# A change to a kernel

A Trainium2 kernel in Tile. Each change is traced through the code before it is run; then its result is given, and at the end why.

## The inputs

From the reference program:

~~~python
D_MODEL = 1024
BATCH = 1
SEQ = 256
DEPTH = 2
CTX_LEN = 256
GRID_W = 64
HEAD_DIM = 64
BRANCH_W = D_MODEL // 2
N_BRANCH = 4
NA_HEADS = BRANCH_W // HEAD_DIM
NA_WIN_H = 8
NA_WIN_W = 16
ROPE_THETA = 10000.0
ROPE_AXIS_DIM = HEAD_DIM // 2
ROPE_FREQS = ROPE_AXIS_DIM // 2
FNET_GROUPS = 4
FNET_GROUP_W = BRANCH_W // FNET_GROUPS
GMLP_CHUNK = 128
GMLP_GROUPS = 8
GMLP_GROUP_W = BRANCH_W // GMLP_GROUPS
HGRN_HEADS = 8
HGRN_DK = BRANCH_W // HGRN_HEADS
HGRN_DV = BRANCH_W // HGRN_HEADS
HGRN_CHUNK = 64
EPS = 1e-6
F_FLOOR = 1e-30
NEG_INF = -1e30
F32 = jnp.float32
IN_NAMES = ('a_q', 'a_k', 'a_v', 'a_g', 'b_x', 'b_g', 'c_u', 'c_v', 'c_g',
            'd_q', 'd_f_fwd', 'd_f_bwd', 'd_i', 'd_g', 'gate_0', 'gate_1', 'gate_2', 'gate_3')
IN_SIZES = (BRANCH_W,) * 14 + (D_MODEL,) * N_BRANCH
IN_W = 14 * BRANCH_W + N_BRANCH * D_MODEL
kernel_name = 'hybrid_gated_branch_flow_block'
_drawn_inputs = setup_inputs
def setup_inputs(seed: int = 0) -> dict:
    key = jax.random.key(seed)
    ks = jax.random.split(key, 18)
    def nrm(k, shape, scale):
        return jax.random.normal(k, shape, F32) * scale
    return {
        'x': nrm(ks[0], (BATCH, SEQ, D_MODEL), 1.0),
        'c': nrm(ks[1], (BATCH, D_MODEL), 1.0),
        'ctx': nrm(ks[2], (BATCH, CTX_LEN, D_MODEL), 1.0),
        'c_ctx': nrm(ks[3], (D_MODEL,), 1.0),
        'w_ada': nrm(ks[4], (DEPTH, D_MODEL, 3 * D_MODEL), D_MODEL ** -0.5),
        'b_ada': nrm(ks[5], (DEPTH, 3 * D_MODEL), 0.02),
        'g_pre': 1.0 + nrm(ks[6], (DEPTH, D_MODEL), 0.02),
        'g_post': 1.0 + nrm(ks[7], (DEPTH, D_MODEL), 0.02),
        'w_in': nrm(ks[8], (DEPTH, D_MODEL, IN_W), D_MODEL ** -0.5),
        'na_rpb': nrm(ks[9], (DEPTH, NA_HEADS, 2 * NA_WIN_H - 1, 2 * NA_WIN_W - 1), 0.5),
        'fnet_w': nrm(ks[10], (DEPTH, FNET_GROUPS, FNET_GROUP_W, FNET_GROUP_W), FNET_GROUP_W ** -0.5),
        'gmlp_norm_g': 1.0 + nrm(ks[11], (DEPTH, BRANCH_W), 0.02),
        'gmlp_ws': nrm(ks[12], (DEPTH, GMLP_GROUPS, GMLP_CHUNK, GMLP_CHUNK), GMLP_CHUNK ** -0.5),
        'gmlp_bs': 1.0 + nrm(ks[13], (DEPTH, GMLP_GROUPS, GMLP_CHUNK), 0.02),
        'hgrn_lb_logits': nrm(ks[14], (DEPTH, 2, BRANCH_W), 0.5),
        'hgrn_norm_g': 1.0 + nrm(ks[15], (DEPTH, BRANCH_W), 0.02),
        'w_branch': nrm(ks[16], (DEPTH, N_BRANCH, BRANCH_W, D_MODEL), BRANCH_W ** -0.5),
        'w_out': nrm(ks[17], (DEPTH, D_MODEL, D_MODEL), D_MODEL ** -0.5),
    }
def setup_inputs(seed=0):
    import zlib
    import numpy as np
    out = dict(_drawn_inputs(seed))
    spreads = {}
    factors = {'g_post': 3.794,
     'gmlp_norm_g': 22.497,
     'gmlp_bs': 22.401,
     'hgrn_norm_g': 29.742,
     'na_rpb': 8.0}
    for name, (base, spread) in spreads.items():
        noise = np.random.default_rng([zlib.crc32(name.encode()), seed]).standard_normal(out[name].shape)
        drawn = base * np.exp(spread * noise) if base else spread * noise
        out[name] = jnp.asarray(drawn.astype(out[name].dtype))
    for name, factor in factors.items():
        out[name] = (out[name] * factor).astype(out[name].dtype)
    return out
~~~

## The kernel

This version passes the check below. Parts that the changes do not touch are left out, as marked.

~~~python
import heapq
from contextlib import ExitStack
import numpy as np
import concourse.bass as bass
import concourse.tile as tile
from concourse import mybir
from concourse._compat import with_exitstack
F32 = mybir.dt.float32
F32R = mybir.dt.float32r
BF16 = mybir.dt.bfloat16
I32 = mybir.dt.int32
U8 = mybir.dt.uint8
AF = mybir.ActivationFunctionType
ALU = mybir.AluOpType
AX = mybir.AxisListType
D = 1024
NK = 8
EPS = 1e-6
NLEV = 6
NSLOT = 16
NFIRST = 5
AHEAD = 1
LATEM = 6
EARLYW = (6,)
NAMES = ['a_q', 'a_k', 'a_v', 'a_g', 'b_x', 'b_g', 'c_u', 'c_v', 'c_g', 'd_q', 'd_f_fwd', 'd_f_bwd', 'd_i', 'd_g']
TGROUPS = ['a_v', 'c_v', 'd_i']
MGROUPS = [n for n in NAMES if n not in TGROUPS]
def V(ap, off, dims):
    part = list(ap.ap)[0]
    return bass.AP(tensor=ap.tensor, offset=ap.offset + off, ap=[list(part)] + [list(d) for d in dims])
def bc(ap, n):
    dims = [list(d) for d in list(ap.ap)]
    return bass.AP(tensor=ap.tensor, offset=ap.offset, ap=dims + [[0, n]])
class Clock:
    PARTS = 256
    def __init__(self, nc):
        self.nc = nc
        self.pe = self.act = self.dve = self.pool = self.sp = self.dma = 0.0
        self.ready = 0.0
        self.mode, self.table = (128, 128), None
        self.written, self.read, self.rings, self.last, self.over = {}, {}, {}, {}, set()
        self.port = dict(dve=0.0, pool=0.0)
    def places(self, ap):
        if ap.tensor.name not in self.rings:
            return []
        (step, np_), *dims = [list(d) for d in ap.ap]
        first, free = divmod(ap.offset, step) if step else (0, ap.offset)
        low = free + sum(min(0, s * (n - 1)) for s, n in dims)
        high = free + sum(max(0, s * (n - 1)) for s, n in dims)
        g = self.rings[ap.tensor.name][1]
        return [(ap.tensor.name, h, i) for h in range(first // 64, (first + np_ - 1) // 64 + 1)
                for i in range(low // g, high // g + 1)]
    def tile(self, ring, bufs, name, psum):
        held = self.rings.setdefault(ring, [])
        free = 0.0
        if len(held) >= bufs:
            free = self.last.get(held.pop(self.first(held)), 0.0)
        held.append(name)
        self.rings[name] = (free, 512 if psum else self.PARTS)
    def first(self, held):
        over = [i for i, name in enumerate(held) if name in self.over]
        return min(over, key=lambda i: self.last.get(held[i], 0.0)) if over else 0
    def free(self, place):
        ring, bufs = place
        held = self.rings.get(ring, [])
        return self.last.get(held[self.first(held)], 0.0) if len(held) >= bufs else 0.0
    def when(self, ins, outs, own):
        t = 0.0
# ... lines 69 to 81 left out
    def done(self, ins, outs, own, t):
        for ap in ins:
            for k in self.places(ap):
                self.read.setdefault(k, {})[own] = t
                self.last[k[0]] = t
        for ap in outs:
            for k in self.places(ap):
                self.written[k] = t, own
                self.read.pop(k, None)
                self.last[k[0]] = t
    def product(self, out, lhsT, rhs, cost):
        mode = tuple(32 if n <= 32 else 64 if n <= 64 else 128 for n in (lhsT.shape[0], lhsT.free_size()))
        t = self.when([(lhsT, 0.1), (rhs, 0.0)], [out], "pe")
        if mode != self.mode:
            self.pe += 0.23 if mode == (128, 128) else 0.09
            self.mode = mode
        self.pe = max(self.pe, t) + cost / 1000
        self.done([lhsT, rhs], [out], "pe", self.pe + 0.16)
        self.ready = max(self.ready, self.pe + 0.16)
    def matmul(self, out, lhsT, rhs, **kw):
        self.nc.tensor.matmul(out, lhsT=lhsT, rhs=rhs, **kw)
        n, m = rhs.free_size(), lhsT.free_size()
        if lhsT.dtype == F32R:
            c = n / 2.4 + 13.5
        else:
            both = (4 if m <= 32 else 2 if m <= 64 else 1) * (2 if lhsT.shape[0] <= 64 else 1)
            c = 2 * max(2 * n / 2.4 / both, 110 if both == 1 else 20 if both == 4 and m > 32 else 30 if both == 2 else 10)
        self.product(out, lhsT, rhs, c)
    def transpose(self, out, in_, identity):
        self.nc.tensor.transpose(out, in_, identity)
        self.product(out, in_, identity, 110)
class Eng:
    OUT = ("out", "accum_out")
    def __init__(self, clock, eng, name):
        self._c, self._e, self._n = clock, eng, name
    def __getattr__(self, op):
        f = getattr(self._e, op)
        def call(*a, **k):
# ... lines 120 to 124 left out
            ins = [x for what, x in aps if what not in self.OUT] + (outs if op == "copy_predicated" else [])
            psum = any(x.tensor.name in c.rings and c.rings[x.tensor.name][1] == 512 for x in ins)
            out = outs[0]
            n = max(x.free_size() for x in ins + outs[:1])
# ... lines 129 to 135 left out
            if me == "act":
                t = 0.83 * n + 95 + (90 if "accum_out" in k else 0)
                func = k.get("func", a[2] if len(a) > 2 else None)
                if func in (AF.Sigmoid, AF.Exp) and func != c.table:
                    c.table, t = func, t + 1290
            elif me == "pool":
                t = (2.16 if op == "tensor_tensor" else 1.2) * n + 190
            else:
                fast = op in ("tensor_scalar", "tensor_copy") and not psum
                t = (0.53 if fast else 1.045) * n + 66 + (80 if "accum_out" in k else 0)
            start = max(getattr(c, me), c.when([(x, 0) for x in ins], outs, me))
            two = not psum and (len(ins) > 1 and ins[1].free_size() > 1 or me == "dve" and fast)
            if two and me in c.port and op != "copy_predicated":
                start = max(start, max(v for k, v in c.port.items() if k != me))
                c.port[me] = start + t / 1000
# ... lines 151 to 155 left out
class Tiles:
    def __init__(self, clock, pool, bufs, psum=False, known=True):
        self.c, self.p, self.bufs, self.psum, self.known = clock, pool, bufs, psum, known
    def tile(self, shape, dt, name, tag=None, bufs=None):
        t = self.p.tile(shape, dt, name=name, **({"tag": tag} if tag else {}), **({"bufs": bufs} if bufs else {}))
        own = t[tuple(slice(None) for _ in shape)].tensor.name
        self.c.tile((id(self), tag if self.known else own), bufs or self.bufs, own, self.psum)
        return t
class Order:
    LAG, NEAR, BUSY, RAWS = 0.1, 0.3, 0.6, 3
    def __init__(self, clock, dma, prepare):
        self.c, self.dma, self.prepare = clock, dma, prepare
        self.heap, self.n, self.open = [], 0, set()
        self.units, self.raw, self.ready = [], [], {}
        self.flight = {"w": 0, "v": 0, "s": 0, "a": 0}
        self.room = {"w": 4, "v": 1, "s": 1, "a": 3}
    def spawn(self, name, gen):
        self.open.add(name)
        heapq.heappush(self.heap, (self.c.ready + self.LAG, self.n, name, gen))
        self.n += 1
    def step(self):
# ... lines 177 to 179 left out
        try:
            next(gen)
        except StopIteration:
            self.open.discard(name)
# ... lines 184 to 188 left out
    def tick(self):
        self.load()
        while self.heap and self.heap[0][0] <= self.c.pe:
            self.step()
            self.load()
    def need(self, *names):
        for name in names:
            while any(o == name or o.startswith(name + ".") for o in self.open):
                self.step()
                self.load()
    def load(self, force=False):
        keep = self.c.ready
        while self.transfer(force) or any(self.advance(item, force) for item in self.raw):
            if force:
                break
        self.c.ready = keep
    def transfer(self, force):
        if not self.units or len(self.raw) >= self.RAWS:
            return False
        u = self.units[0]
        if not force and u["kind"] in "wv" and self.c.free(self.place) > self.c.pe + self.NEAR:
            return False
        self.units.pop(0)
        self.raw.append(dict(u=u, raw=self.dma(u), gen=None, ask=None))
        return True
    def advance(self, item, force):
# ... lines 215 to 223 left out
        eng, at = item["ask"]
        if not force and eng and (getattr(c, eng) > c.pe + self.BUSY or at() > max(c.pe, getattr(c, eng)) + self.NEAR):
            return False
        try:
            item["ask"] = next(item["gen"])
        except StopIteration as e:
            self.ready[u["key"]] = e.value
            self.raw.remove(item)
            self.c.over.add(item["raw"].tensor.name)
        return True
    def take(self, key):
        while key not in self.ready:
            n = len(self.raw) + len(self.units), [id(i["ask"]) for i in self.raw]
            self.load(True)
            assert n != (len(self.raw) + len(self.units), [id(i["ask"]) for i in self.raw]), key
        return self.ready.pop(key)
    def release(self, kind="w"):
        self.flight[kind] -= 1
    def run(self, tasks):
        for t in tasks:
            self.c.ready = self.c.pe
            for what in t:
                if what is not None:
                    self.need(*what)
                self.c.ready = self.c.pe
                self.tick()
        while self.heap:
            self.step()
@with_exitstack
def block(ctx: ExitStack, tc: tile.TileContext, a: dict, out: bass.AP):
    nc = tc.nc
    ck = Clock(nc)
    def pool(name, bufs, known=True, **kw):
        return Tiles(ck, ctx.enter_context(tc.tile_pool(name=name, bufs=bufs, **kw)), bufs, "space" in kw, known)
    cst = pool("cst", 1, False)
    res = pool("res", 1, False)
    wp = pool("wp", 4)
    slot = pool("slot", NSLOT, False)
# ... lines 262 to 265 left out
    PS = bass.MemoryType.PSUM
    pp = pool("pp", 3, space=PS)
    psm = pool("psm", 3, space=PS)
    phg = pool("phg", 1, space=PS)
    mm, transpose = ck.matmul, ck.transpose
    act, dve, gps = Eng(ck, nc.scalar, "act"), Eng(ck, nc.vector, "dve"), Eng(ck, nc.gpsimd, "pool")
    sync = Eng(ck, nc.sync, "sp")
    def ps_big(name):
        return pp.tile([128, 512], F32, name=name, tag="pp")
    def ps_sm(name):
        return psm.tile([128, 512], F32, name=name, tag="sm")
    def ps_hg(name):
        return phg.tile([128, 2, 512], F32, name=name, tag="hg")
    def big(shape, name, dt=F32):
        return slot.tile(shape, dt, name=name, tag="slot")
    def bigs(n, width, name, dt=F32, tags=None):
        per = n // len(tags) if tags else 1024 // width
        tiles = {}
        def at(i):
            if i // per not in tiles:
                shape, key = [128, min(per, n), width], f"{name}_{i // per}"
                tiles[i // per] = hg.tile(shape, dt, name=key, tag=tags[i // per]) if tags else big(shape, key, dt)
            return tiles[i // per][:, i % per, :]
        return at
    def const(key, shape, dt=F32):
        t = cst.tile(shape, dt, name="c_" + key)
        sync.dma_start(t, a[key])
        return t
    def rsqrt(v, shape, name):
        seed = sml.tile(shape, I32, name=name + "_i", tag="nwi")
        dve.tensor_scalar(out=seed, in0=v.bitcast(I32), scalar1=1, scalar2=None, op0=ALU.logical_shift_right)
        dve.tensor_scalar(out=seed, in0=seed, scalar1=-1.0, scalar2=float(0x5F3759DF), op0=ALU.mult, op1=ALU.add)
        y = sml.tile(shape, F32, name=name + "_y", tag="nwy")
        t = sml.tile(shape, F32, name=name + "_t", tag="nwt")
        src = seed.bitcast(F32)
        for i in range(3):
            if i:
                dve.scalar_tensor_tensor(out=t, in0=v, scalar=0.25 ** i, in1=src, op0=ALU.mult, op1=ALU.mult)
            else:
                dve.tensor_tensor(out=t, in0=src, in1=v, op=ALU.mult)
            dve.tensor_tensor(out=t, in0=t, in1=src, op=ALU.mult)
            dve.scalar_tensor_tensor(out=y, in0=t, scalar=-3.0, in1=src, op0=ALU.add, op1=ALU.mult)
            src = y
        return y
    def split(hi, lo, x, eng=None):
        act.activation(hi, x, AF.Copy)
        (eng or dve).tensor_tensor(out=lo, in0=x, in1=hi.bitcast(F32), op=ALU.subtract)
    cBox = []
    def dma(u):
        n = u["src"].free_size() * u["src"].shape[0] // 128
        if u["kind"] == "a":
            raw = big([128, n], u["key"])
        else:
            raw = wp.tile([128, n], F32, name=u["key"], tag="raw", bufs=3)
        sync.dma_start(raw, u["src"])
        return raw
    def prepare(u, raw):
        landed = lambda: ck.when([(raw, 0)], [], None)
        if u["kind"] == "v":
            for s in u["streams"]:
                yield "dve", landed
                junk = t2k.tile([128, 1024], BF16, name=u["key"] + "j", tag="t2k")
# ... lines 328 to 334 left out
        if u["kind"] == "s":
            nth = [key for key, _ in first].index(u["key"])
            if nth == NFIRST - 1:
                hl = hg.tile([128, 2, n], F32R, name=u["key"] + "hl", tag="Q")
                hi, lo = hl[:, 0, :], hl[:, 1, :]
            elif nth == NFIRST - 2:
                hi, lo = (hg.tile([128, n], F32R, name=u["key"] + x, tag=tag) for x, tag in (("h", "Sd"), ("l", "gs")))
            else:
                hi, lo = big([128, n], u["key"] + "h", F32R), big([128, n], u["key"] + "l", F32R)
        else:
            hi = wp.tile([128, n], F32R, name=u["key"] + "h", tag="whi", bufs=4)
            lo = wp.tile([128, n], F32R, name=u["key"] + "l", tag="wlo", bufs=4)
        yield "act", lambda: ck.when([(raw, 0)], [hi], "act")
        act.activation(hi, raw, AF.Copy)
        yield "dve", lambda: ck.when([(raw, 0), (hi, 0)], [lo], "dve")
        dve.tensor_tensor(out=lo, in0=raw, in1=hi.bitcast(F32), op=ALU.subtract)
        return hi, lo
    od = Order(ck, dma, prepare)
    od.place = (id(wp), "raw"), 3
    def unit(key, src, kind="w", **kw):
        od.units.append(dict(key=key, src=src.rearrange("p k c -> p (k c)"), kind=kind, **kw))
        return key
    hhi = res.tile([128, NK, 512], F32R, name="hhi")
    hlo = res.tile([128, NK, 512], F32R, name="hlo")
    def proj(ps, w, cols):
        hi, lo = w
        for k in range(NK):
            s = slice(k * 128, k * 128 + 128)
            mm(ps, lhsT=hi[:, s], rhs=hlo[:, k, cols], start=k == 0, stop=False)
            mm(ps, lhsT=lo[:, s], rhs=hhi[:, k, cols], start=False, stop=False)
            mm(ps, lhsT=hi[:, s], rhs=hhi[:, k, cols], start=False, stop=k == NK - 1)
            if k < NK - 1:
                yield
    scA = cst.tile([128, 2, 8], F32, name="scA")
    shB = cst.tile([128, 2, 8], F32, name="shB")
    def set_mod(l, sh, sc):
        for s in range(2):
            dve.tensor_tensor(out=shB[:, s, :], in0=sh[:, :, s], in1=bada[:, l, 0:8], op=ALU.add)
            dve.tensor_tensor(out=scA[:, s, :], in0=sc[:, :, s], in1=bada[:, l, 8:16], op=ALU.add)
            dve.scalar_tensor_tensor(out=scA[:, s, :], in0=scA[:, s, :], scalar=1.0, in1=gpre[:, l, :],
                                     op0=ALU.add, op1=ALU.mult)
    def cond_rows():
        cB = bigs(2, D, "cB")
        for s in range(2):
            sync.dma_start(cB(s), a["crow"][:, s, :].to_broadcast([128, D]))
            sg = big([128, D], "cBs")
            act.activation(sg, cB(s), AF.Sigmoid)
            dve.tensor_tensor(out=cB(s), in0=cB(s), in1=sg, op=ALU.mult)
        return cB
    def sum_rows(acc, name):
        ps = ps_sm(name + "ss")
        for t in range(acc.free_size() // 128):
            for j in range(0, 128, 32):
                mm(ps[j:j + 32, t:t + 1], lhsT=acc[:, t * 128 + j:t * 128 + j + 32], rhs=ones, start=True, stop=True)
        return ps
    def rms_rows(ps, nt, name):
        v = sml.tile([128, nt], F32, name=name + "v", tag="ss")
        dve.tensor_scalar(out=v, in0=ps[:, 0:nt], scalar1=1.0 / D, scalar2=EPS, op0=ALU.mult, op1=ALU.add)
        r = rsqrt(v, [128, nt], name)
        yield
        R = ps_sm(name + "R")[:, 0:nt * 128]
        for t in range(nt):
            mm(R[:, t * 128:t * 128 + 128], lhsT=r[:, t:t + 1].to_broadcast([128, 128]), rhs=eye8, start=True, stop=True)
        return R
    def residual(s, x, O, acc, name):
        over4 = lambda R: V(R, 0, [[0, 4], [1, 256]])
        R = yield from rms_rows(sum_rows(acc, name + "o"), 2, name + "o")
        for q in range(2):
            dve.tensor_tensor(out=O[q], in0=O[q], in1=over4(R), op=ALU.mult)
            dve.tensor_tensor(out=x[q], in0=x[q], in1=O[q], op=ALU.add)
            act.activation(O[q], x[q], AF.Square)
        dve.tensor_tensor(out=O[0], in0=O[0], in1=O[1], op=ALU.add)
        for n in (2, 1):
            dve.tensor_tensor(out=O[0][:, 0:n, :], in0=O[0][:, 0:n, :], in1=O[0][:, n:2 * n, :], op=ALU.add)
        yield
        R = yield from rms_rows(sum_rows(O[0][:, 0, :], name + "x"), 2, name + "x")
        for q in range(2):
            y = O[q]
            dve.tensor_tensor(out=y, in0=x[q], in1=over4(R), op=ALU.mult)
            for jj in range(4):
                scale_shift(4 * q + jj, s, y[:, jj, :])
    def scale_shift(k, s, y):
        cols = slice(s * 256, s * 256 + 256)
        act.activation(y, y, AF.Identity, scale=scA[:, s, k:k + 1], bias=shB[:, s, k:k + 1])
        split(hhi[:, k, cols], hlo[:, k, cols], y)
    cT = const("cT", [128, NK, 2])
    xF = [hg.tile([128, 4, 512], F32, name=f"xT{q}", tag=tag) for q, tag in enumerate("FK")]
    xT = [xF[q // 2][:, q % 2 * 2:q % 2 * 2 + 2, :] for q in range(4)]
    for q in range(4):
        sync.dma_start(xT[q], a["xT"][:, 2 * q:2 * q + 2].rearrange("p k s t -> p k (s t)"))
    eye = const("eye", [128, 128])
    bada = const("bada", [128, 2, 24])
    gpre = const("gpre", [128, 2, 8])
    sel = const("sel", [128, 2])
    bada1 = cst.tile([128, 8], F32, name="bada1")
    eye8 = cst.tile([128, 128], F32, name="eye8")
    gps.tensor_scalar(out=eye8, in0=eye, scalar1=-0.125, scalar2=None, op0=ALU.mult)
    ones = cst.tile([128, 1], F32, name="ones")
    gps.memset(ones, 1.0)
    def start(first, rest):
        cs = cst.tile([128, NK, 32], F32, name="cs")
        gps.memset(cs, 0.0)
        csig = cst.tile([128, NK, 2], F32, name="csig")
        act.activation(csig, cT, AF.Sigmoid)
        dve.tensor_tensor(out=cs[:, :, 0:2], in0=csig, in1=cT, op=ALU.mult)
        dve.tensor_scalar(out=bada1, in0=bada[:, 0, 8:16], scalar1=1.0, scalar2=None, op0=ALU.add)
        acc = big([128, 2, 512], "xacc")
        act.activation(acc, xT[0], AF.Square)
        for q in range(1, 4):
            sq = big([128, 2, 512], f"xq{q}")
            act.activation(sq, xT[q], AF.Square)
            dve.tensor_tensor(out=acc, in0=acc, in1=sq, op=ALU.add)
        dve.tensor_tensor(out=acc[:, 0, :], in0=acc[:, 0, :], in1=acc[:, 1, :], op=ALU.add)
        od.load()
        ss = sum_rows(acc[:, 0, :], "x0")
        def ada(j):
            ps = ps_sm(f"ada{j}")[:, 0:256]
            for half in range(2):
                w = od.take(f"wa{j}{half}")
                for k in range(4):
                    mm(ps[32 * k:32 * k + 32, :], lhsT=cs[:, 4 * half + k, :], rhs=w[:, k * 256:k * 256 + 256],
                       start=half == 0, stop=half == 1, skip_group_check=True)
                od.release("a")
                od.load()
            rows = t2k.tile([128, 256], F32, name=f"adarows{j}", tag="t1k", bufs=3)
            act.activation(rows, ps, AF.Copy)
            return rows
        rows = [ada(j) for j in range(AHEAD)]
        R = yield from rms_rows(ss, 4, "x0")
        places = [ps_big, ps_big, ps_big, ps_sm, ps_sm]
        gens = []
        def more(upto):
            for g in gens:
                while g[1] < upto:
                    next(g[0], None)
                    g[1] += 1
        for j in range(NK):
            dve.tensor_tensor(out=xT[j // 2][:, j % 2, :], in0=xT[j // 2][:, j % 2, :], in1=R, op=ALU.mult)
            if j + AHEAD < NK:
                rows.append(ada(j + AHEAD))
            tps = ps_hg(f"adaT{j}")[:, 0, :]
            for i in range(2):
                mm(tps[:, 2 * i:2 * i + 2], lhsT=rows[j][:, i * 128:i * 128 + 128], rhs=sel, start=True, stop=True)
            dve.tensor_scalar(out=shB[:, :, j], in0=tps[:, 0:2], scalar1=bada[:, 0, j:j + 1], scalar2=None, op0=ALU.add)
            dve.tensor_scalar(out=scA[:, :, j], in0=tps[:, 2:4], scalar1=bada1[:, j:j + 1], scalar2=gpre[:, 0, j:j + 1],
                              op0=ALU.add, op1=ALU.mult)
            for s in range(2):
                scale_shift(j, s, xT[j // 2][:, j % 2, s * 256:s * 256 + 256])
            if 1 <= j <= len(first):
                key, _ = first[j - 1]
                w = od.take(key)
                ps = places[j - 1]("first" + key)
                gens.append([proj(ps, w, slice(0, 512)), 0, ps])
            more(j)
        rest()
        for (gen, _, ps), (_, done) in zip(gens, first):
# ... lines 491 to 493 left out
    masks = cst.tile([128, NLEV, 64], U8, name="masks")
    biast = cst.tile([128, 5, 256], F32, name="biast")
    gps.memset(biast[:, 4, :], 0.0)
    lb1 = cst.tile([128, 8], F32, name="lb1")
    om1 = cst.tile([128, 8], F32, name="om1")
    gts = [cst.tile([128, 8, 2], F32, name=f"gt{l}") for l in range(2)]
    mod1 = cst.tile([128, 16, 2], F32, name="mod1")
    swap = [i ^ 16 for i in range(32)]
    def lower_bounds(lbl):
        lbt = sml.tile([128, 8], F32, name="lbt", bufs=1)
        lmx = sml.tile([128, 8], F32, name="lmx", bufs=1)
        le = sml.tile([128, 2, 8], F32, name="le", bufs=1)
        dve.tensor_tensor(out=lmx, in0=lbl[:, 0, :], in1=lbl[:, 1, :], op=ALU.max)
        for i in range(2):
            dve.tensor_tensor(out=le[:, i, :], in0=lbl[:, i, :], in1=lmx, op=ALU.subtract)
        act.activation(le, le, AF.Exp)
        dve.tensor_tensor(out=lbt, in0=le[:, 0, :], in1=le[:, 1, :], op=ALU.add)
# ... lines 511 to 513 left out
        dve.tensor_tensor(out=lb1, in0=le[:, 0, :], in1=le[:, 1, :], op=ALU.add)
        dve.tensor_tensor(out=lb1, in0=lb1, in1=le[:, 0, :], op=ALU.subtract)
        dve.tensor_scalar(out=lb1, in0=lb1, scalar1=0.0, scalar2=None, op0=ALU.max)
        dve.tensor_scalar(out=om1, in0=lb1, scalar1=-1.0, scalar2=1.0, op0=ALU.mult, op1=ALU.add)
    def layer(l, stream, first):
# ... lines 519 to 521 left out
        ns = nw // 2
        allc = slice(0, nQ)
        tasks = []
        hp = [slice(0, 64), slice(64, 128)]
        def munit(name, m):
            return unit(f"w{l}{name}{m}", a["win"][l, MGROUPS.index(name) * 4 + m])
        def task(f):
            tasks.append(f())
        def sig(ps, name):
            sg = t2k.tile([128, ps.free_size()], F32, name=name + "sg", tag="sg", bufs=2)
            act.activation(sg, ps, AF.Sigmoid)
            return sg
        def simple(key, name, done, cols=allc):
            if L0 and len(first) < NFIRST:
                od.units[-1]["kind"] = "s"
                first.append((key, done))
                return
            def f():
                w = od.take(key)
                ps = ps_big(name)[:, 0:cols.stop - cols.start]
                yield from proj(ps, w, cols)
                od.release()
                done(ps)
            task(f)
        hst = [{} for _ in range(2)]
        I = bigs(4, 512, f"I{l}")
        yDf = bigs(4, nQ, f"yD{l}")
        QT = ns * 512
        I_open = [True]
        def gate_done(m, d):
            def done(ps):
                st, j = hst[m // 2], m % 2
                if "F" not in st:
                    st["F"] = hg.tile([128, 2, 2, 2, 256], F32, name=f"F{l}{m}", tag="F")
                    st["K"] = hg.tile([128, 2, 2, 2, 256], F32, name=f"K{l}{m}", tag="K")
                F, K = st["F"][:, 1 - d, :, j, :], st["K"][:, d, :, j, :]
                ps = ps.rearrange("p (s t) -> p s t", s=2)
                act.activation(F, ps, AF.Sigmoid)
                act.activation(K, ps, AF.Sigmoid, scale=-1.0)
                if not L0:
                    c = slice(d * 4 + m, d * 4 + m + 1)
                    dve.tensor_scalar(out=F, in0=F, scalar1=om1[:, c], scalar2=lb1[:, c], op0=ALU.mult, op1=ALU.add)
                    dve.tensor_scalar(out=K, in0=K, scalar1=om1[:, c], scalar2=None, op0=ALU.mult)
                dve.tensor_scalar(out=F, in0=F, scalar1=1e-30, scalar2=None, op0=ALU.max)
            return done
        def query_done(m):
            def done(ps):
                st = hst[m // 2]
                if "Q" not in st:
                    st["Q"] = hg.tile([128, 2, ns, 2, 256], F32, name=f"Q{l}{m}", tag="Q")
                act.activation(st["Q"][:, 0, :, m % 2, :], ps.rearrange("p (s t) -> p s t", s=ns), AF.Copy)
                if m % 2:
                    K, Q = st["K"], st["Q"]
                    dve.tensor_tensor(out=V(Q, QT, [[1, QT]]), in0=V(K, 0, [[1, QT]]), in1=V(K, 1024, [[1, QT]]), op=ALU.add)
            return done
        def dgate_done(m):
            def done(ps):
                st = hst[m // 2]
                sg = sig(ps, f"dg{l}{m}")
                if "gs" not in st:
                    st["gs"] = hg.tile([128, 2, nQ], F32, name=f"gs{l}{m}", tag="gs")
                dve.scalar_tensor_tensor(out=st["gs"][:, m % 2, :], in0=ps, scalar=hng[:, l, m:m + 1], in1=sg,
                                         op0=ALU.mult, op1=ALU.mult)
                if m % 2:
                    od.spawn(f"D{l}.{m // 2}", hgrn(m // 2, **st))
            return done
        def hgrn_proj(g):
            for m in (2 * g, 2 * g + 1):
                for d, name in enumerate(('d_f_fwd', 'd_f_bwd')):
                    simple(munit(name, m), f"z{name}{l}{m}", gate_done(m, d), slice(0, 512))
            for m in (2 * g, 2 * g + 1):
                simple(munit('d_q', m), f"q{l}{m}", query_done(m))
            for m in (2 * g, 2 * g + 1):
                simple(munit('d_g', m), f"dg{l}{m}", dgate_done(m))
        def toks(name, dst, tts):
            keys = [unit(f"w{l}{name}{u}", a["wtk"][l, TGROUPS.index(name), u]) for u in range(4)]
            def f():
                pss = []
                for u, key in enumerate(keys):
                    hi, lo = od.take(key)
                    for n, tt in enumerate(tts):
                        if u == 0:
                            pss.append((ps_sm if n == 3 else ps_big)(f"{name}{l}{tt}"))
                        c = slice(tt * 128, tt * 128 + 128)
                        for k in range(2 * u, 2 * u + 2):
                            s = slice(k % 2 * 512, k % 2 * 512 + 512)
                            mm(pss[n], lhsT=hlo[:, k, c], rhs=hi[:, s], start=k == 0, stop=False)
                            mm(pss[n], lhsT=hhi[:, k, c], rhs=lo[:, s], start=False, stop=False)
                            mm(pss[n], lhsT=hhi[:, k, c], rhs=hi[:, s], start=False, stop=k == NK - 1)
                            yield
                        if u == 3:
# ... lines 613 to 616 left out
        def head_sums(ps, x, n):
            for w in range(n):
                for j in range(0, 128, 32):
                    mm(ps[j:j + 32, 2 * w:2 * w + 2], lhsT=x[:, w * 128 + j:w * 128 + j + 32], rhs=hsel, start=True, stop=True)
        def hgrn(g, F, K, Q, gs):
            n_ = f"h{l}{g}"
            nW = QT // 128
            Sd = hg.tile([128, 2, nW, 64], F32, name=n_ + "Sd", tag="Sd")
            def products(name, keys, queries):
                ps = ps_hg(n_ + name)
                for W in range(nW):
                    for p in range(2):
                        for i in range(2):
                            mm(ps[hp[p], i, W * 64:W * 64 + 64], lhsT=keys(hp[i], W, p), rhs=queries(hp[i], W, p),
                               start=True, stop=True)
                return ps[:, :, 0:nW * 64].rearrange("p i (w t) -> p i w t", t=64)
            flat = lambda x, d, c: V(x, d * QT + c, [[1, 64]])
# ... lines 634 to 637 left out
            S = V(F, 0, [[nW * 128, 2], [128, nW], [1, 128]])
            tot, NB, h = F, 1024, 1
            turns = lambda step, n: [d for d in ([2 * h, n // (2 * h)], [step + h, 2], [1, h]) if d[1] > 1]
            for lev in range(NLEV + 1):
                ki = big([128, QT], n_ + f"ki{lev}")
                act.activation(V(ki, 0, [[2 * h, QT // (2 * h)], [h, 2], [1, h]]), V(K, 0, turns(1024, QT)), AF.Copy)
                yield
# ... lines 645 to 658 left out
                nt = (hs.tile([128, 2, NB // 2], F32, name=n_ + f"t{lev}", tag=f"tot{lev}") if lev > 1
                      else t2k.tile([128, 2, NB // 2], F32, name=n_ + "t1", tag="t2k") if lev
# ... lines 661 to 690 left out
            st = t2k.tile([128, 2, 2, 2, 64], F32, name=n_ + "st", tag="t2k")
# ... lines 692 to 722 left out
            v = sml.tile([128, nw * 4], F32, name=n_ + "v", tag="v8")
# ... lines 724 to 734 left out
        def new_y(name):
            return bigs(4, nQ, f"yh{name}{l}", F32R), bigs(4, nQ, f"yl{name}{l}", F32R)
        def rope(src, dst, name):
            sh = t2k.tile([128, 256], F32, name=name + "sh", tag="t1k", bufs=3)
            dve.stream_shuffle(sh, src, swap)
            dve.tensor_tensor(out=sh, in0=sh, in1=sinT, op=ALU.mult)
            dve.tensor_tensor(out=dst, in0=src, in1=cosT, op=ALU.mult)
            dve.tensor_tensor(out=dst, in0=dst, in1=sh, op=ALU.add)
        def attention(m, qkt, Vt, ag, y2):
# ... lines 744 to 751 left out
            for qt in range(2):
# ... lines 753 to 758 left out
                for i in range(2):
                    n_, n = f"a{l}{m}{i}{qt}", 2 * qt + i
                    P = t2k.tile([128, 512], F32, name=n_ + "P", tag="P", bufs=4)
                    mx = sml.tile([128, 1], F32, name=n_ + "mx", tag="mx")
# ... lines 763 to 765 left out
                    nm = sml.tile([128, 1], F32, name=n_ + "nm", tag="nm")
# ... lines 767 to 769 left out
            for P, nm in Pq:
                sm = sml.tile([128, 1], F32, name=f"a{l}{m}sm", tag="smx")
# ... lines 772 to 785 left out
            if L0:
# ... lines 787 to 794 left out
                for ps in pss:
                    nm = sml.tile([128, 2], F32, name=f"a{l}{m}cnm", tag="cnm")
                    sm = sml.tile([128, 2], F32, name=f"a{l}{m}csm", tag="csm")
                    dve.tensor_reduce(out=nm, in_=ps.rearrange("p (a b) -> p a b", a=2), axis=AX.X, op=ALU.max, negate=True)
                    P = t2k.tile([128, 512], F32, name=f"a{l}{m}cP", tag="P", bufs=4)
# ... lines 800 to 832 left out
            y = t2k.tile([128, nQ], F32, name=f"ya{l}{m}", tag="t2k")
            dve.tensor_tensor(out=y, in0=ops, in1=ag, op=ALU.mult)
            split(y2[0](m), y2[1](m), y)
        def attention_gates():
            sa = bigs(4, nQ, f"sa{l}")
            for m in range(4):
                def done(ps, m=m):
                    sg = sig(ps, f"ag{l}{m}")
                    dve.tensor_tensor(out=sa(m), in0=ps, in1=sg, op=ALU.mult)
                simple(munit('a_g', m), f"ag{l}{m}", done)
            y2 = new_y('A')
            return y2, lambda: attention_tasks(sa, y2)
        def attention_tasks(sa, y2):
            Vt = bigs(4, 512, f"V{l}")
            toks('a_v', Vt, range(4))
            for m in range(4):
                kq, kk = munit('a_q', m), munit('a_k', m)
                def f(m=m, kq=kq, kk=kk):
                    yield (f"A{l}.{m - 2}",)
                    QK = big([128, 1024], f"QK{l}{m}")
                    q, k = QK[:, 0:nQ], QK[:, 512:1024]
                    QR = t2k.tile([128, 512], F32, name=f"QR{l}{m}", tag="QR", bufs=2)
# ... lines 855 to 870 left out
        def fourier_weights(ab):
            for q in range(2):
                aps = ps_sm(f"f{l}{q}ab")
                for g in range(2):
                    for i in range(2):
                        c = g * 256 + i * 128
                        mm(aps[:, c:c + 128], lhsT=dftc[:, i * 128:i * 128 + 128], rhs=wf[:, 2 * q + g, :], start=True, stop=True)
                act.activation(ab[:, 2 * q:2 * q + 2, :].rearrange("p a b -> p (a b)"), aps, AF.Copy)
            if L0:
                sync.dma_start(wf, a["wf"][1])
            yield
        def fourier(q, ab, z, sg, y2):
# ... lines 883 to 908 left out
            for b in range(n // 2):
# ... lines 910 to 914 left out
                y = t2k.tile([128, 512], F32, name=n_ + "y", tag="t2k")
# ... lines 916 to 921 left out
        def silu_held(ps, name):
            sg = sig(ps, name)
            sh = t2k.tile([128, nQ], F32, name=name + "sh", tag="sh", bufs=2)
            dve.tensor_tensor(out=sh, in0=ps, in1=sg, op=ALU.mult)
            return sh
        ab = []
        def fourier_begin():
            ab.append(big([128, 4, 256], f"f{l}AB"))
            od.spawn(f"B{l}.w", fourier_weights(ab[0]))
# ... lines 931 to 936 left out
                    def f(q=q, g=g, kx=kx, box=box):
                        w = od.take(kx)
                        ps = ps_big(f"bx{l}{q}{g}")[:, 0:nQ]
                        yield from proj(ps, w, allc)
                        od.release()
                        if g == 0:
                            box["z"] = big([128, 2, nQ], f"z{l}{q}")
                        act.activation(box["z"][:, g, :], ps, AF.Copy)
# ... lines 945 to 947 left out
                    def f(q=q, g=g, kg=kg, box=box):
                        w = od.take(kg)
                        ps = ps_big(f"bg{l}{q}{g}")[:, 0:nQ]
                        yield from proj(ps, w, allc)
                        od.release()
                        if g == 0:
                            box["sh"] = big([128, 2, nQ], f"sb{l}{q}")
                        sg = sig(ps, f"bg{l}{q}{g}")
                        dve.tensor_tensor(out=box["sh"][:, g, :], in0=ps, in1=sg, op=ALU.mult)
                        if g:
                            od.spawn(f"B{l}.{q}", fourier(q, ab[0], box["z"], box["sh"], y2))
                    task(f)
            return y2
        def gmlp_tasks():
            vn = bigs(nw, 512, f"vn{l}")
            toks('c_v', vn, range(nw))
            def mix():
# ... lines 965 to 967 left out
                ss = sml.tile([128, nw], F32, name=f"vss{l}", tag="vss")
                for t in range(nw):
                    sq = t2k.tile([128, 512], F32, name=f"vsq{l}", tag="t2k")
# ... lines 971 to 989 left out
            for m in range(4):
                kg, ku = munit('c_g', m), munit('c_u', m)
                def f(m=m, kg=kg, ku=ku):
# ... lines 993 to 1003 left out
                    y = t2k.tile([128, nQ], F32, name=n_ + "y", tag="t2k")
# ... lines 1005 to 1012 left out
        G = sml.tile([128, 2, 8], F32, name=f"gg{l}", tag="gg", bufs=2)
        def merge(r, y2, need, fill=(), turn=1, ms=range(8), cols=allc):
            fill, pair = list(fill), [None]
            n = cols.stop - cols.start
# ... lines 1017 to 1071 left out
        def merge_tokens(r, y2, need, turn=1):
            for u in range(2):
# ... lines 1074 to 1097 left out
                task(f)
        def turned(u):
            for j in (4 * u, 4 * u + 2):
                ps = ps_sm(f"mt{j}")
                for k in range(2):
                    for tt in range(2):
                        transpose(ps[:, k * 256 + tt * 128:k * 256 + tt * 128 + 128],
                                  mT(tt)[:, (j + k) * 128:(j + k) * 128 + 128], eye)
                split(V(mh(j), 0, [[1, 512]]), V(ml(j), 0, [[1, 512]]), ps)
            yield
        def across(ps_of, src_of, dst, rhs):
            for u in range(2):
                ps = ps_sm(ps_of + str(u))
                for j in range(4):
                    if rhs is None:
                        transpose(ps[:, j * 128:j * 128 + 128], src_of(4 * u + j), eye)
                    else:
                        mm(ps[:, j * 128:j * 128 + 128], lhsT=src_of(4 * u + j), rhs=rhs, start=True, stop=True)
                act.activation(dst[:, u * 512:u * 512 + 512], ps, AF.Copy)
        xt = None if L0 else bigs(2, 1024, "xt")
        Gr = None if L0 else bigs(1, 1024, "Gr")
        def residual_rows(x):
            for tt in range(2):
                across(f"xt{tt}", lambda j: x[j // 4][:, j % 4, tt * 128:tt * 128 + 128], xt(tt), None)
                yield
        def gate_rows():
            across("Gr", lambda j: G[:, 0, j:j + 1].to_broadcast([128, 128]), Gr(0), eye8)
            yield
        def finish_tokens():
            keys = [[unit(f"wo{l}{u}{q}", a["wot"][u, q]) for q in range(4)] for u in range(2)]
            def f():
                O = bigs(2, 1024, "Ot")
                ss = sml.tile([128, 2, 2], F32, name="oss", tag="oss", bufs=1)
                yield ("M.0", "Gr")
                for u in range(2):
                    pss = []
                    for q in range(4):
                        if u == 0 and q == 2:
                            yield ("M.1",)
                        for tt in token_product(pss, keys[u][q], q, 3, (mh, ml), f"o{u}"):
                            if tt is not None:
                                c = slice(u * 512, u * 512 + 512)
                                sq = t2k.tile([128, 512], F32, name=f"osq{u}{tt}", tag="t2k")
# ... lines 1141 to 1143 left out
                for tt in range(2):
                    v = sml.tile([128, 1], F32, name=f"ov{tt}", tag="ov")
# ... lines 1146 to 1154 left out
        def finish(s):
            keys = [unit(f"wo{l}{s}{j}", a["wout"][l, j]) for j in range(8)]
            def f():
# ... lines 1158 to 1160 left out
                O = [big([128, 4, 256], f"O{l}{s}{q}") for q in range(2)]
                acc = t2k.tile([128, 256], F32, name=f"oacc{l}{s}", tag="oacc", bufs=2)
                c = slice(s * 256, s * 256 + 256)
                for j in range(8):
# ... lines 1165 to 1174 left out
                    sq = acc if j == 0 else t2k.tile([128, 256], F32, name=f"osq{l}", tag="t1k", bufs=3)
# ... lines 1176 to 1183 left out
        def then(f):
            def g():
                f()
                yield
            task(g)
        def wait(*names):
            def g():
                yield names
            task(g)
        def gates():
            for s in range(ns):
                dve.tensor_tensor(out=G[:, s, :], in0=gts[l][:, :, s], in1=bada[:, l, 16:24], op=ALU.add)
                dve.tensor_tensor(out=G[:, s, :], in0=G[:, s, :], in1=gpost[:, l, :], op=ALU.mult)
# ... lines 1197 to 1251 left out
    T = layer(0, stream, first)
# ... lines 1253 to 1264 left out
    def rest():
        m32 = big([128, NLEV, 64], "m32", I32)
        sync.dma_start(m32, a["masks"])
        dve.tensor_copy(masks, m32)
        for t, key in late_consts:
            sync.dma_start(t, a[key])
        sync.dma_start(wf, a["wf"][0])
        lower_bounds(lbl)
    def later(key, shape):
        t = cst.tile(shape, F32, name="c_" + key)
        late_consts.append((t, key))
        return t
# ... lines 1277 to 1286 left out
    wf = cst.tile([128, 4, 128], F32, name="wf")
# ... lines 1288 to 1323 left out
    ada = g["w_ada"]
# ... lines 1325 to 1331 left out
    cols = np.concatenate([np.arange(512) + 512 * NAMES.index(n) for n in MGROUPS] + [np.arange(7168, 11264)])
    o["win"] = c(win[:, :, cols].reshape(2, 8, 128, 76, 128).transpose(0, 3, 2, 1, 4))
    cols = np.concatenate([np.arange(512) + 512 * NAMES.index(n) for n in TGROUPS])
# ... lines 1335 to 1346 left out
    bias = np.where(valid, g["na_rpb"][:, :, ri, ci], f(-1e30))
# ... lines 1348 to 1356 left out
def kernel(**inputs):
# ... lines 1358 to 1361 left out
    for name, v in _layout(inputs).items():
        arrays["in_" + name] = v
        args[name] = nc.dram_tensor("in_" + name, v.shape, mybir.dt.from_np(v.dtype), kind="ExternalInput").ap()
    out = nc.dram_tensor("out", (2, 128, 1024), F32, kind="ExternalOutput").ap()
# ... lines 1366 to 1370 left out
~~~

## The check

Each version is built for the chip and then run in the instruction-level simulator with its race detector on. The run must end, and the outputs must be finite and agree with the reference within bounds. A version can fail by a data race, a semaphore race, a deadlock, NaN or inf, wrong values, a read of memory that it has not written, or a refusal by the build. The simulator fills memory that was never written with NaN and refuses most reads of bytes that still belong to an earlier tile. Tile gives a tile its slot at its first write; tiles of one tag take their slots in the order in which the code first writes them, while other ready work may be reordered; a deadlock over slots is found when the kernel is built.

## Change 1, to the kernel above

~~~diff
--- before.py
+++ after.py
@@ -19,7 +19,6 @@
 NLEV = 6
 NSLOT = 16
 NFIRST = 5
-AHEAD = 1
 LATEM = 6
 EARLYW = (6,)
 NAMES = ['a_q', 'a_k', 'a_v', 'a_g', 'b_x', 'b_g', 'c_u', 'c_v', 'c_g', 'd_q', 'd_f_fwd', 'd_f_bwd', 'd_i', 'd_g']
@@ -387,12 +386,12 @@
             for j in range(0, 128, 32):
                 mm(ps[j:j + 32, t:t + 1], lhsT=acc[:, t * 128 + j:t * 128 + j + 32], rhs=ones, start=True, stop=True)
         return ps
-    def rms_rows(ps, nt, name):
+    def rms_rows(ps, nt, name, R=None):
         v = sml.tile([128, nt], F32, name=name + "v", tag="ss")
         dve.tensor_scalar(out=v, in0=ps[:, 0:nt], scalar1=1.0 / D, scalar2=EPS, op0=ALU.mult, op1=ALU.add)
         r = rsqrt(v, [128, nt], name)
         yield
-        R = ps_sm(name + "R")[:, 0:nt * 128]
+        R = ps_sm(name + "R")[:, 0:nt * 128] if R is None else R
         for t in range(nt):
             mm(R[:, t * 128:t * 128 + 128], lhsT=r[:, t:t + 1].to_broadcast([128, 128]), rhs=eye8, start=True, stop=True)
         return R
@@ -408,15 +407,14 @@
             dve.tensor_tensor(out=O[0][:, 0:n, :], in0=O[0][:, 0:n, :], in1=O[0][:, n:2 * n, :], op=ALU.add)
         yield
         R = yield from rms_rows(sum_rows(O[0][:, 0, :], name + "x"), 2, name + "x")
-        for q in range(2):
-            y = O[q]
-            dve.tensor_tensor(out=y, in0=x[q], in1=over4(R), op=ALU.mult)
-            for jj in range(4):
-                scale_shift(4 * q + jj, s, y[:, jj, :])
-    def scale_shift(k, s, y):
-        cols = slice(s * 256, s * 256 + 256)
-        act.activation(y, y, AF.Identity, scale=scA[:, s, k:k + 1], bias=shB[:, s, k:k + 1])
-        split(hhi[:, k, cols], hlo[:, k, cols], y)
+        for k in range(NK):
+            conditioned(k, s, x[k // 4][:, k % 4, :], R, O[k // 4][:, k % 4, :])
+    def conditioned(k, s, x, R, y):
+        hi, lo = (h[:, k, s * 256:s * 256 + 256] for h in (hhi, hlo))
+        shift = shB[:, s, k:k + 1]
+        dve.scalar_tensor_tensor(out=y, in0=x, scalar=scA[:, s, k:k + 1], in1=R, op0=ALU.mult, op1=ALU.mult)
+        act.activation(hi, y, AF.Identity, bias=shift)
+        dve.scalar_tensor_tensor(out=lo, in0=y, scalar=shift, in1=hi.bitcast(F32), op0=ALU.add, op1=ALU.subtract)
     cT = const("cT", [128, NK, 2])
     xF = [hg.tile([128, 4, 512], F32, name=f"xT{q}", tag=tag) for q, tag in enumerate("FK")]
     xT = [xF[q // 2][:, q % 2 * 2:q % 2 * 2 + 2, :] for q in range(4)]
@@ -438,15 +436,16 @@
         act.activation(csig, cT, AF.Sigmoid)
         dve.tensor_tensor(out=cs[:, :, 0:2], in0=csig, in1=cT, op=ALU.mult)
         dve.tensor_scalar(out=bada1, in0=bada[:, 0, 8:16], scalar1=1.0, scalar2=None, op0=ALU.add)
-        acc = big([128, 2, 512], "xacc")
-        act.activation(acc, xT[0], AF.Square)
-        for q in range(1, 4):
+        ss = ps_sm("x0ss")
+        for q in range(4):
             sq = big([128, 2, 512], f"xq{q}")
             act.activation(sq, xT[q], AF.Square)
-            dve.tensor_tensor(out=acc, in0=acc, in1=sq, op=ALU.add)
-        dve.tensor_tensor(out=acc[:, 0, :], in0=acc[:, 0, :], in1=acc[:, 1, :], op=ALU.add)
+            for k in range(2):
+                for t in range(4):
+                    for j in range(0, 128, 32):
+                        mm(ss[j:j + 32, t:t + 1], lhsT=sq[:, k, t * 128 + j:t * 128 + j + 32], rhs=ones,
+                           start=q + k + t == 0, stop=q == 3 and k == 1, skip_group_check=True)
         od.load()
-        ss = sum_rows(acc[:, 0, :], "x0")
         def ada(j):
             ps = ps_sm(f"ada{j}")[:, 0:256]
             for half in range(2):
@@ -459,8 +458,19 @@
             rows = t2k.tile([128, 256], F32, name=f"adarows{j}", tag="t1k", bufs=3)
             act.activation(rows, ps, AF.Copy)
             return rows
-        rows = [ada(j) for j in range(AHEAD)]
-        R = yield from rms_rows(ss, 4, "x0")
+        def turned(j):
+            tps = held[:, 0, 4 * j:4 * j + 4]
+            for i in range(2):
+                mm(tps[:, 2 * i:2 * i + 2], lhsT=rows[j][:, i * 128:i * 128 + 128], rhs=sel, start=True, stop=True)
+            dve.tensor_scalar(out=shB[:, :, j], in0=tps[:, 0:2], scalar1=bada[:, 0, j:j + 1], scalar2=None, op0=ALU.add)
+            dve.tensor_scalar(out=scA[:, :, j], in0=tps[:, 2:4], scalar1=bada1[:, j:j + 1], scalar2=gpre[:, 0, j:j + 1],
+                              op0=ALU.add, op1=ALU.mult)
+        held = ps_hg("x0R")
+        roots = rms_rows(ss, 4, "x0", held[:, 1, :])
+        next(roots)
+        rows = [ada(0)]
+        turned(0)
+        R = yield from roots
         places = [ps_big, ps_big, ps_big, ps_sm, ps_sm]
         gens = []
         def more(upto):
@@ -469,17 +479,14 @@
                     next(g[0], None)
                     g[1] += 1
         for j in range(NK):
-            dve.tensor_tensor(out=xT[j // 2][:, j % 2, :], in0=xT[j // 2][:, j % 2, :], in1=R, op=ALU.mult)
-            if j + AHEAD < NK:
-                rows.append(ada(j + AHEAD))
-            tps = ps_hg(f"adaT{j}")[:, 0, :]
-            for i in range(2):
-                mm(tps[:, 2 * i:2 * i + 2], lhsT=rows[j][:, i * 128:i * 128 + 128], rhs=sel, start=True, stop=True)
-            dve.tensor_scalar(out=shB[:, :, j], in0=tps[:, 0:2], scalar1=bada[:, 0, j:j + 1], scalar2=None, op0=ALU.add)
-            dve.tensor_scalar(out=scA[:, :, j], in0=tps[:, 2:4], scalar1=bada1[:, j:j + 1], scalar2=gpre[:, 0, j:j + 1],
-                              op0=ALU.add, op1=ALU.mult)
+            if j:
+                turned(j)
             for s in range(2):
-                scale_shift(j, s, xT[j // 2][:, j % 2, s * 256:s * 256 + 256])
+                c = slice(s * 256, s * 256 + 256)
+                x = xT[j // 2][:, j % 2, c]
+                conditioned(j, s, x, R[:, c], x)
+            if j + 1 < NK:
+                rows.append(ada(j + 1))
             if 1 <= j <= len(first):
                 key, _ = first[j - 1]
                 w = od.take(key)
~~~

### Trace

1. Hunks in order.
 - Constant `AHEAD` is removed.
 - `rms_rows` gains a parameter `R`, an optional destination in place of a `sm` tile.
 - `residual` and `scale_shift` become `conditioned(k, s, x, R, y)`, which touches `scA`, `shB`, `hhi`, `hlo` and `O`.
 - In `start`, `xacc` and its DVE adds go. There are four `xq` tiles (tag `slot`) and 128 one-column matmuls accumulating in `ss` (tag `sm`, one bank).
 - `turned(j)` and `held = ps_hg("x0R")` arrive: two banks, bank 0 for the ada columns, bank 1 for R.
 - The generator `roots` is advanced by hand.
 - In the loop, `turned(j)` and `conditioned` come before `ada(j + 1)`.

2. Does `ss` accumulate correctly with so few starts? The flag is `start=q + k + t == 0`.
 - At q=0, k=0, t=0 the inner loop runs j=0, 32, 64, 96, so four matmuls carry the start, one per quadrant. By the Trainium skill's PSUM page, each clears the bits of the 2 KiB bank on its own quadrant and sets column 0.
 - At t=1, j=0 there is no start. The bit of column 1 is clear, so it overwrites and sets; t=2 and t=3 do the same.
 - At k=1, t=0 the bit is set and it adds. At q=1 to 3 all add.
 - The last trip, q=3, k=1, t=3, carries the stop, as do all sixteen matmuls of that k.
 
 Every column gets 8 products of 128 rows, the full 1024. `scalar1=1.0 / D` still fits.

3. Could a start be reordered after another column's write? All sixteen matmuls of q=0, k=0 write the one bank of `ss`, and within a tile two TensorE instructions on one bank get queue order, so they stay in code order. Adds to a given column follow its earlier write. Later q wait for later squares. Nothing makes t=1 ready ahead of t=0. The shapes are legal: `lhsT` [128,32], `rhs` [128,1], output at partitions j to j+31. `skip_group_check=True` covers the partly started group, as in `ada`. The DVE read `ps[:, 0:nt]` covers 4 written columns on 128 partitions.

4. Slot tag: before, `xacc` plus `xq1..3` made four tiles; now `xq0..3` make four of the same 4096 bytes. Each is last read by PE, whose operands are `sq` and `ones` only, so their release hangs on nothing later.

5. The generator: `next(roots)` computes `v` and the root and stops at the bare `yield`. `held[:, 1, :]` is [128,512], equal to `nt * 128`. `R = yield from roots` resumes it, runs four start/stop matmuls of 128 columns and receives the returned R. In that call `R is None` is false, so no `sm` tile is made. `start` no longer suspends there but is still a generator, because the `yield from` stands in it. Its caller is left out; the printed `step` catches `StopIteration`. In `residual`, R defaults to None and behaves as before.

6. Names: `turned` reads `rows` and `held` by closure. `held` is set before the call, and `rows = [ada(0)]` stands before `turned(0)`. The other `turned(u)` lives inside `layer`, a separate scope. `rows.append(ada(j + 1))` at j=0 gives index 1 before `turned(1)`; at j=6 it gives index 7; at j=7 the guard stops it.

7. Bank 0 of `held`: `turned(0)` writes columns 0 to 3, `turned(4)` 16 to 19, `turned(7)` 28 to 31. Each start clears bits only, and no product accumulates there, so other columns' data stays. PE writing columns 4 to 7 while DVE reads 0 to 3 would be a bank collision, but Tile serializes a same-bank pair of two engines within a tensor. R lies in bank 1, also tracked. The cost is waiting; there is no cycle, since DVE's reads of group j need only group j's matmuls.

8. PSUM slots: `phg` has one buffer of two banks, so total banks stay 3+3+2=8. `held` is last read by `conditioned` at j=7. Between its first write and that point no other `ps_hg` is called: `ada` uses `ps_sm`, `places` uses big and sm, and `rest` uses none. Later `hgrn` calls come after.
 
 Tag `sm`, 3 buffers: `ss` frees after `v`. At j=4 `ada(5)` comes, then place 3; at j=5 `ada(6)`, then place 4. At j=6 `ada(7)` finds two held and one free once `ada(6)` is copied out. That is looser than before, when R also occupied one.

9. Weight order: before, `ada0`, `ada1`, then at j=1 `ada2` followed by the first weight. Now `ada(0)`, `ada(1)` at the end of j=0, `ada(2)` at j=1, then `od.take(key)`. The take order is identical. Tag `t1k` has 3 buffers and at most two rows are live.

10. `conditioned` arithmetic: old `(x*R)*scA + shB`; new y = `(x*scA)*R`, hi = round(y + shift), lo = `(y + shift) - hi`. These are the same values up to fp32 rounding. In the DVE call the `scalar` comes after in0 with op0, then in1 with op1, so the subtraction has the right sign. ScalarE's scale is left at its default of one. Both engines form y + shift in fp32, so hi + lo stays consistent.

11. Operand legality: the first instruction has one PSUM tensor (R) and a [128,1] SBUF scalar; the last reads y and hi, both starting at partition 0. `lo` and `hi` are written as F32R by DVE and ACT, as `split` did. In-place `y` = `x` has identical element order. The DVE read of hi after ACT's write is a tracked dependency.

12. Shapes: in `start`, x is [128,256] and `R[:, c]` is [128,256] for s=0 and s=1. In `residual`, R is 256 wide, and `x[k // 4][:, k % 4, :]` and O's slice are 256 wide. The matmuls of `sum_rows(O[0][:, 0, :])` read O[0] before k=0 overwrites it; that order is tracked. `scA[:, s, k]` is written by `turned(k)` before `conditioned(k, ...)` in layer 0, and by `set_mod` in layer 1, whose call site is left out and not in the diff.

13. Weighing: no fault was found. The riskiest new access is the `ss` accumulation where columns 1 to 3 never carry a start; it is closed by `start=q + k + t == 0` firing once in each quadrant before any other column. Next is R sharing `held` with the ada columns, closed by its separate bank 1 and by no other `ps_hg` before j=7. What remains is `start`'s unseen caller and the shifted issue order. The forecast is a pass.

Verdict before the run: it passes the check (chance of passing: 87 in 100).

### Result

The version passed the check. It also gave the right result on a Trainium2 chip.

## Why change 1 passed

A near version deadlocked:

~~~text
DeadlockException: Deadlock detected!
Tile ada7_600 (needed by I-601, InstMatmult from kernel.py::101) is waiting for a slot of tag 'sm' of pool 'psm' (bufs=3); all of that tag's slots are held by firstw0d_f_bwd1_507, firstw0d_q0_561, x0R_328.
Tile q01_717 (needed by I-718, InstMatmult from kernel.py::101) is waiting for a slot of tag 'pp' of pool 'pp' (bufs=3); all of that tag's slots are held by firstw0d_f_bwd0_422, firstw0d_f_fwd0_387, firstw0d_f_fwd1_464.
Tile w0a_g1h_764 (needed by I-766, InstActivation from kernel.py::119) is waiting for a slot of tag 'whi' of pool 'wp' (bufs=4); all of that tag's slots are held by w0a_g0h_727, w0d_g0h_551, w0d_g1h_607, w0d_q1h_498.
[cut]
~~~

From that version to this one:

~~~diff
--- before.py
+++ after.py
@@ -387,10 +387,10 @@
                 mm(ps[j:j + 32, t:t + 1], lhsT=acc[:, t * 128 + j:t * 128 + j + 32], rhs=ones, start=True, stop=True)
         return ps
-    def rms_rows(ps, nt, name):
+    def rms_rows(ps, nt, name, R=None):
         v = sml.tile([128, nt], F32, name=name + "v", tag="ss")
         dve.tensor_scalar(out=v, in0=ps[:, 0:nt], scalar1=1.0 / D, scalar2=EPS, op0=ALU.mult, op1=ALU.add)
         r = rsqrt(v, [128, nt], name)
         yield
-        R = ps_sm(name + "R")[:, 0:nt * 128]
+        R = ps_sm(name + "R")[:, 0:nt * 128] if R is None else R
         for t in range(nt):
             mm(R[:, t * 128:t * 128 + 128], lhsT=r[:, t:t + 1].to_broadcast([128, 128]), rhs=eye8, start=True, stop=True)
@@ -460,5 +460,5 @@
             return rows
         def turned(j):
-            tps = ps_hg(f"adaT{j}")[:, 0, :]
+            tps = held[:, 0, 4 * j:4 * j + 4]
             for i in range(2):
                 mm(tps[:, 2 * i:2 * i + 2], lhsT=rows[j][:, i * 128:i * 128 + 128], rhs=sel, start=True, stop=True)
@@ -466,5 +466,6 @@
             dve.tensor_scalar(out=scA[:, :, j], in0=tps[:, 2:4], scalar1=bada1[:, j:j + 1], scalar2=gpre[:, 0, j:j + 1],
                               op0=ALU.add, op1=ALU.mult)
-        roots = rms_rows(ss, 4, "x0")
+        held = ps_hg("x0R")
+        roots = rms_rows(ss, 4, "x0", held[:, 1, :])
         next(roots)
         rows = [ada(0)]
~~~

The tight place is tag `sm`, three buffers. The first-weight accumulators `places[3]` and `places[4]` take two at j=4 and j=5 and stay open through the loop, since their last product, which comes after it, reads `hhi` and `hlo` at k=7, which `conditioned(7, ...)` writes. At j=6, `ada(7)` needs a third.

In the near version R was also an `sm` tile. Its last read is `conditioned(7, ...)`, whose `scA[:, s, k:k + 1]` comes from `turned(7)`, which reads `rows[7]` from `ada(7)`. So x0R could not be freed before ada7, and ada7 could get no slot. The message names these holders: firstw0d_f_bwd1_507, firstw0d_q0_561 and x0R_328. The `pp` and `whi` lines are likely the queue behind it.

`roots = rms_rows(ss, 4, "x0", held[:, 1, :])` breaks the cycle by moving R into bank 1 of the single `hg` tile. `tps = held[:, 0, 4 * j:4 * j + 4]` keeps `turned` from asking for a second `hg` tile while `held` lives.

The kernel before the change also kept R in `sm`, but its last read multiplied `xT` by R alone. That does not need ada7, so it could run early and free the slot.

The deciding rule, that the releases of all of a tag's slots must not depend on the tile waiting for one of them, follows from the code and the message.

The trace in hindsight. The forecast was right. Step 8 decided it: it counts two `sm` tiles held and one free for `ada(7)`, and finds no other `ps_hg` request while `held` lives. The gap is in steps 8 and 10: the order `(x*scA)*R` is checked for its values, but not for making R's last read wait on `ada(7)`, which is why moving R was necessary and not merely "looser than before". Step 13 ranks the `ss` accumulation as riskiest, and the near run points to slots instead. The result settles the doubts about accumulation with a single start per quadrant, on the chip too, and about `start`'s unseen caller. Steps 5 and 12 rested partly on left-out lines, as they say.

To carry over. When a reordered expression makes the last read of a long-lived PSUM tile depend on a later product, count the slots of its tag at the last such product and check that, if that product needs a slot of the same tag, one can come free without it. If the tile is moved to another tag, check who else asks for that tag while it lives.
